# A change to a kernel

A Trainium2 kernel in raw Bass. Each change is traced through the code before it is run; then its result is given, and at the end why.

## The inputs

From the reference program:

~~~python
D_MODEL = 1024
BATCH = 1
SEQ = 256
DEPTH = 2
CHUNK = 64
MEM_LEN = 256
Q_BLOCK = 128
N_MIXERS = 2
DA_HEADS = 6
DA_HEAD_DIM = 64
DA_WIDTH = DA_HEADS * 2 * DA_HEAD_DIM
HG_HEADS = 6
HG_KEY_DIM = 128
HG_VAL_DIM = 128
HG_KEY_WIDTH = HG_HEADS * HG_KEY_DIM
HG_VAL_WIDTH = HG_HEADS * HG_VAL_DIM
MEM_HEADS = 4
MEM_HEAD_DIM = 64
MEM_WIDTH = MEM_HEADS * MEM_HEAD_DIM
MIX_WIDTH = DA_WIDTH + MEM_WIDTH
D_FF_DENSE = 2816
N_EXPERTS = 8
TOP_K = 2
D_FF_EXPERT = 3584
EPS = 1e-6
MASK_VALUE = -1e30
N_A = (DEPTH + 1) // 2
N_B = DEPTH // 2
F32 = jnp.float32
RET_HEADS = 4
RET_DK = 256
RET_DV = 512
RET_CHUNK = 128
MLA_HEADS = 8
MLA_NOPE = 128
MLA_ROPE = 64
MLA_V = 128
MLA_Q_RANK = 256
MLA_KV_RANK = 256
ATTN_Q_BLOCK = 128
MOBA_HEADS = 16
MOBA_DH = D_MODEL // MOBA_HEADS
MOBA_BLOCK = 256
MOBA_TOPK = 3
MOBA_Q_CHUNK = 32
ROPE_THETA = 10000.0
LN_EPS = 1e-5
RMS_EPS = 1e-6
NEG = -1e30
DN_ALPHA = (2.0 * DEPTH) ** 0.25
DN_BETA = (8.0 * DEPTH) ** -0.25
N_ODD = DEPTH // 2
def setup_inputs(seed=0):
    out = dict(first_inputs(seed))
    for name, value in second_inputs(seed + 1).items():
        if name != "x":
            out[name + "_2"] = value
    for name, value in third_inputs(seed + 2).items():
        if name != "x":
            out[name + "_3"] = value
    return out
def setup_inputs(seed=0):
    import zlib
    import numpy as np
    out = dict(_drawn_inputs(seed))
    spreads = {}
    factors = {'a_mem_norm': 8.0,
     'b_out_norm': 3.324,
     'b_mem_norm': 8.0,
     'q_norm_even_2': 8.0,
     'kv_norm_even_2': 8.0,
     'norm_post_3': 2.958,
     'mlstm_conv_b_3': 2.692}
    for name, (base, spread) in spreads.items():
        noise = np.random.default_rng([zlib.crc32(name.encode()), seed]).standard_normal(out[name].shape)
        drawn = base * np.exp(spread * noise) if base else spread * noise
        out[name] = __import__('jax').numpy.asarray(drawn.astype(out[name].dtype))
    for name, factor in factors.items():
        out[name] = (out[name] * factor).astype(out[name].dtype)
    return out
~~~

## The kernel

This version passes the check below. Parts that the changes do not touch are left out, as marked.

~~~python
from contextlib import ExitStack, contextmanager
import numpy as np
import concourse.bass as bass
from concourse import mybir
F32 = mybir.dt.float32
F32R = mybir.dt.float32r
I32 = mybir.dt.int32
U32 = mybir.dt.uint32
ACT = mybir.ActivationFunctionType
ALU = mybir.AluOpType
AX_X = mybir.AxisListType.X
ds = bass.ds
P = 128
S = 256
# ... lines 15 to 72 left out
    rows, at = [], {}
    def add(key, name, offset, n):
        at[key] = sum(r[2] for r in rows)
# ... lines 76 to 154 left out
def grouped_loads(w, nk, outer, inner, pick):
    def loads(p):
        out = []
        for kk in range(nk):
            rows = pick(w[kk * P:(kk + 1) * P, :], p)
            out.append((lambda slot, kk=kk: slot[:, kk * outer * inner:(kk + 1) * outer * inner]
# ... lines 161 to 165 left out
class Stream:
# ... lines 167 to 173 left out
        self.at = 0
# ... lines 175 to 198 left out
        m.bank, m.before = group % SLOTS, i + group // SLOTS
        m.halves = i * (per * r.parts) + (r.halves + j * r.parts)
# ... lines 201 to 230 left out
    def round_weights(self, act, m, halves=(0, 1)):
        k = self.k
        for h in halves[0:m.r.parts]:
# ... lines 234 to 245 left out
            k.nc.scalar.activation(self.part(k.w_hi, b, m), src, ACT.Copy).then_inc(k.hi_ready, 1)
    def rest_of_weights(self, dve, m, halves=(0, 1)):
        k = self.k
        for h in halves[0:m.r.parts]:
            dve.wait_ge(k.hi_ready, m.halves + (h + 1))
            b = (m.buffer + h) % 2
            src = m.r.part_view(k.ring[:, m.slot, :], m.j, h)
            k.nc.vector.tensor_tensor(self.part(k.w_lo, b, m), src, self.part(k.w_hi, b, m).bitcast(F32),
                                      ALU.subtract).then_inc(k.lo_ready, 1)
# ... lines 255 to 274 left out
    def each_with_next(self, eng, runs, prepare, body, side, evict_first=False):
# ... lines 276 to 280 left out
        for n, r in enumerate(runs):
# ... lines 282 to 301 left out
    def products(self, pe, m, by_chunk=False):
# ... lines 303 to 310 left out
        for h in range(max(r.parts, 1)):
            kind = r.kinds[h]
            if r.split:
                b = (m.buffer + h) % 2
                w_hi, w_lo = self.part(k.w_hi, b, m), self.part(k.w_lo, b, m)
                rounds = ((k.hi_ready, ((w_hi, src[0]), (w_hi, src[1]))), (k.lo_ready, ((w_lo, src[0]),)))
            else:
                rounds = ((None, ((k.ring[:, m.slot, 0:nk * width].rearrange("p (k c) -> p k c", k=nk), src),)),)
            for o in range(width // P if kind == "F" else r.tiles):
# ... lines 320 to 333 left out
                for n, c in ((n, c) for n in range(len(rounds)) for c in range(nk)):
# ... lines 335 to 342 left out
                    for i, (w, x) in enumerate(passes):
                        if r.kind == "R":
                            lhs, rhs = (k.w_hi, k.w_lo)[n][:, b, c * width:c * width + P], x[:, c, :]
# ... lines 346 to 359 left out
    def stage(self, name, side=None, extra=(), source=(), features=None, norm=False, heads=None,
# ... lines 361 to 368 left out
        with stage(k, name) as st:
# ... lines 370 to 388 left out
            def quads(q):
                return [(i, slice(4 * i, min(4 * i + 4, source[q][0].shape[1]))) for i in range(2)]
# ... lines 391 to 412 left out
            def _(pe):
                beside = steps.get("pe")
                turn_identity(k, first_turns, 7)
# ... lines 416 to 430 left out
                if last_turns and spare == "six":
                    turn_identity(k, last_turns, 6)
                elif last_turns and spare == "unused":
                    used = [self.place(runs[-1], 0, i).bank for i in range(2)]
                    turn_identity(k, last_turns, 2 * next(b for b in range(SLOTS) if b not in used))
                elif last_turns:
# ... lines 437 to 439 left out
                    turn_identity(k, last_turns, 2 * m.bank)
# ... lines 441 to 454 left out
def turn_identity(k, n, bank):
    for _ in range(n):
        k.nc.tensor.transpose(k.ps[:, bank, 0:P], k.ident[:, :], k.ident[:, :])
# ... lines 458 to 492 left out
        at = x[:, :, ds(p * 512, 512)]
# ... lines 494 to 550 left out
def layer_scales(k, st, halves, w_gain, w_bias, moments=True):
# ... lines 552 to 592 left out
    bank = k.stream.place(run_, 0, halves[1]).bank
# ... lines 594 to 690 left out
        transposed, dve_order = st.sem("transposed"), st.sem("dve_order")
# ... lines 692 to 766 left out
        root_ready, dve_order, scaled = st.sem("root_ready"), st.sem("dve_order"), st.sem("scaled")
# ... lines 768 to 869 left out
def head_steps(k, st, parts, gain, tmp, gate=None):
# ... lines 871 to 895 left out
    def sums():
        turn_identity(k, 6, 2 * taken[0])
# ... lines 898 to 905 left out
    def spread_scales():
        turn_identity(k, 12, 2 * taken[0])
# ... lines 908 to 914 left out
        turn_identity(k, 20, 2 * taken[0])
# ... lines 916 to 950 left out
def unit(scores, values, scale=1.0, mask=None, causal=False, n=S, factor=None, floor=False):
    u = Fields()
    u.scores, u.values, u.scale, u.mask, u.n, u.factor, u.floor = scores, values, scale, mask, n, factor, floor
    u.causal = causal
    u.tiles = [(1, 0, S), (0, S, P)] if causal else [(0, 0, n), (1, S, n)]
    u.blocks = [(0, P, 0, 0), (1, P, P, S)] if causal else \
        [(b, min(P, n - b * P), 0, b * S) for b in range(-(-n // P))]
    u.width = S + P if causal else len(u.blocks) * S
    return u
def attention(k, name, groups, work, last_turns=0, scaled=True):
    nc = k.nc
    units = []
    for g, (us, r0, dv, dst, gate) in enumerate(groups):
        for i, u in enumerate(us):
# ... lines 965 to 970 left out
    with stage(k, name) as st:
        scores_ready, neg_max_ready, exp_done = st.sem("scores_ready"), st.sem("neg_max_ready"), st.sem("exp_done")
        norms_ready, transposed, pt_ready = st.sem("norms_ready"), st.sem("transposed"), st.sem("pt_ready")
        values_done, out_read, dve_order = st.sem("values_done"), st.sem("out_read"), st.sem("dve_order")
# ... lines 975 to 977 left out
        def _(pe):
            for s in range(n_units + 3):
                if s < n_units:
# ... lines 981 to 983 left out
                    for t, at, n in u.tiles:
                        for i, (q, key) in enumerate(u.scores):
# ... lines 986 to 988 left out
                if 2 <= s <= n_units + 1:
                    m = s - 2
                    u = units[m][0]
                    if m == 0:
                        turn_identity(k, 18, 7)
# ... lines 994 to 1020 left out
            turn_identity(k, last_turns, 7)
# ... lines 1022 to 1175 left out
def swiglu(k, name, x, h_in, hidden, gated, raw, weight=None, extra=(), beside=None, features=None):
# ... lines 1177 to 1189 left out
        last = isinstance(e, int) and e == r.experts - 1
# ... lines 1191 to 1196 left out
    with stage(k, name) as st:
        silu_ready, product_ready, hidden_ready = st.sem("silu_ready"), st.sem("product_ready"), st.sem("hidden_ready")
# ... lines 1199 to 1217 left out
        def _(pe):
            for c in range(DC):
                turn(c)
            def expert(e):
                for c in range(per):
                    m = stream.place(r, e, c)
                    for h in range(2):
                        pe.wait_ge(k.lo_ready, m.halves + (h + 1))
                        b = (m.buffer + h) % 2
                        w_hi, w_lo = stream.part(k.w_hi, b, m), stream.part(k.w_lo, b, m)
                        if c < gu:
                            if h == 0 and later(e, c // 2):
                                pe.wait_ge(product_ready, e * gu + (c - 1))
                            passes = ((w_hi, h_in[0]), (w_hi, h_in[1]), (w_lo, h_in[0]))
                            for f in range(2):
                                for kk in range(DC):
                                    if c == 0 and h == 0 and f == 0:
                                        pe.wait_ge(features_split, kk + 1)
                                    for i, (w, src) in enumerate(passes):
                                        last = nc.tensor.matmul(k.ps[:, 2 * (c % 2) + h, f * S:(f + 1) * S],
                                                                w[:, kk, f * P:(f + 1) * P], src[:, kk, :],
                                                                start=(kk == 0 and i == 0),
                                                                stop=(kk == DC - 1 and i == 2))
                        else:
# ... lines 1242 to 1244 left out
                            passes = ((hidden[0], w_hi), (hidden[0], w_lo), (hidden[1], w_hi))
                            for f in range(rows):
                                for t in range(TT):
                                    for i, (src, w) in enumerate(passes):
# ... lines 1249 to 1254 left out
            turn_identity(k, 58, 3)
        @st.block.scalar
        def _(act):
            def expert(e):
                def panel(c):
                    if c < gu:
                        act.wait_ge(k.panel_used, e * per + (r.first + c + 1))
                        if later(e, c // 2):
                            act.wait_ge(product_ready, e * gu + (c - 1))
# ... lines 1264 to 1275 left out
        def _(dve):
            def expert(e):
                def panel(c):
                    if c < gu:
# ... lines 1280 to 1283 left out
                        nc.vector.tensor_tensor(raw[:, c % 2, :], gated[:, c % 2, :], k.ps[:, 2 * (c % 2) + 1, :],
                                                ALU.mult).then_inc(product_ready, 1)
                        dve.wait_ge(product_ready, e * gu + (c + 1))
# ... lines 1287 to 1312 left out
RANK_TILES = [2 if S * 2 // (r + 1) > P else 1 for r in range(EXPERTS)]
TWO_TILE_RANKS = sum(n == 2 for n in RANK_TILES)
TURNED_RANK = TWO_TILE_RANKS - 1
# ... lines 1316 to 1336 left out
    both = pair("picked_both", 14336, 16)[:, :, 0:TURNED_ROOM]
# ... lines 1338 to 1358 left out
    v.chosen, v.place, v.at, v.share = (a(20864 + 16 * i, 2, 8) for i in range(4))
    v.counts, v.ranks, v.order_f = (a(20928 + 8 * i, 1, 8)[:, 0, :] for i in range(3))
def routed_experts(k, v, x, final_gain):
# ... lines 1362 to 1373 left out
    def unit(e, c, t):
        return units[e] + c * per_panel[e] + t
# ... lines 1376 to 1385 left out
    def four(g):
        return g >= TWO_TILE_RANKS * PANELS
    def buffer(g, h):
        return 2 * ((g - TWO_TILE_RANKS * PANELS) % 2) + h if four(g) else h
    def high(g, h):
        b = buffer(g, h)
        return k.w_hi[:, (b + r.halves) % 2, :] if b < 2 else v.w_hi_more[b - 2]
    def low(g, h):
        b = buffer(g, h)
        return k.w_lo[:, (b + r.halves) % 2, :] if b < 2 else v.w_lo_more[b - 2]
# ... lines 1396 to 1405 left out
    def ahead_of(e):
        return 2 if e >= TWO_TILE_RANKS else 1
    def prepared(e, c):
        g = e * PANELS + c
        if e == TWO_TILE_RANKS and c == 0:
            return [g + 1, g + 2]
        return [g + ahead_of(e)] if g + ahead_of(e) < panels else []
    with stage(k, "experts") as st:
        dve_order, exp_ready, exps_done = st.sem("dve_order"), st.sem("exp_ready"), st.sem("exps_done")
# ... lines 1415 to 1419 left out
        silu_ready, product_ready = st.sem("silu_ready"), st.sem("product_ready")
# ... lines 1421 to 1434 left out
        def _(sp):
            sp.wait_ge(order_ready, 1)
            for e in range(EXPERTS):
                expert = sp.value_load(k.order[0:1, e:e + 1], min_val=0, max_val=EXPERTS - 1)
                for c in range(PANELS):
# ... lines 1440 to 1445 left out
                    for h in range(2):
                        cols = slice(h * (SLOT // 2), (h + 1) * (SLOT // 2))
                        if g >= SLOTS:
                            sp.wait_ge(k.lo_ready, r.halves + 2 * (g - SLOTS) + h + 1)
# ... lines 1450 to 1455 left out
            sp.wait_ge(final_loaded, 16)
        @st.block.tensor
        def _(pe):
            def pick(e):
                n = room(e)
                pe.wait_ge(one_hot_ready, gathered(e) + 1)
                if turned_rank(e - 1):
                    pe.wait_ge(hidden_ready, e * GATE_PANELS)
                for i, (d0, d1) in enumerate(fills(e)):
                    number = fills_before(e) + i
                    if i >= 3:
                        pe.wait_ge(picked_ready, number - 2)
                    for d in range(d0, d1):
                        for t in range(TT):
                            last = nc.tensor.matmul(k.ps[:, i % 3, (d - d0) * n:(d - d0 + 1) * n],
                                                    k.xn[:, t, d * P:(d + 1) * P], v.one_hot[:, t, 0:n],
                                                    start=(t == 0), stop=(t == TT - 1))
                    last.then_inc(picks_made, 1)
            def give_back(e):
                n = tiles(e)
                pe.wait_ge(y_ready, gathered(e) + 1)
                for t in range(TT):
                    for d in range(2):
                        for s in range(n):
                            for i, y in enumerate(v.y[n]):
                                last = nc.tensor.matmul(k.ps[:, 4 + 2 * t + d, :],
                                                        v.slots_of[:, s, t * P:(t + 1) * P],
                                                        y[:, s, d * 512:(d + 1) * 512], start=(s == 0 and i == 0),
                                                        stop=(s == n - 1 and i == 1))
                last.then_inc(returned, 1)
            def turn_one_hot(e):
                if turned_rank(e):
                    pe.wait_ge(up_summed, GATE_PANELS)
                    pe.wait_ge(rest_marked, 1)
                elif e > 0:
                    pe.wait_ge(hidden_ready, e * GATE_PANELS)
                for s in range(tiles(e)):
                    for t in range(TT):
                        last = nc.tensor.transpose(k.ps[:, 3, s * S + t * P:s * S + (t + 1) * P],
                                                   v.one_hot[:, t, s * P:(s + 1) * P], k.ident[:, :])
                last.then_inc(turned, 1)
            def turn_hidden(e, c):
                n = tiles(e)
                pe.wait_ge(product_ready, unit(e, c, n))
                if c == 0 and not whole(e):
                    pe.wait_ge(slots_ready, gathered(e) + 1)
                elif e or c:
                    pe.wait_ge(hidden_ready, e * GATE_PANELS + c)
                for j in range(2):
                    for t in range(n):
                        last = nc.tensor.transpose(k.ps[:, 3, (j * n + t) * P:(j * n + t + 1) * P],
                                                   v.gated[:, c % 2, t * S + j * P:t * S + (j + 1) * P],
                                                   k.ident[:, :])
                last.then_inc(transposed, 1)
            def gate_up_turned(e, c):
                g = e * PANELS + c
                banks = turned_banks(c)
                x_hi, _ = v.turned
                if c == 0:
                    pe.wait_ge(hidden_ready, e * GATE_PANELS)
                elif c == 1:
                    pe.wait_ge(up_summed, 1)
                elif c == 2:
                    pe.wait_ge(added, e)
                else:
                    pe.wait_ge(up_summed, c - 1)
                for h in range(2):
                    w_hi, w_lo = (w.rearrange("p (k n) -> p k n", k=4) for w in (high(g, h), low(g, h)))
                    pe.wait_ge(k.hi_ready, r.halves + 2 * g + h + 1)
                    for b in range(4):
                        for kk in range(4):
                            nc.tensor.matmul(k.ps[:, banks + b, 0:2 * TURNED_ROOM], w_hi[:, kk, b * P:(b + 1) * P],
                                             v.turned_both[:, 4 * h + kk, :, :], start=(h == 0 and kk == 0), stop=False)
                    pe.wait_ge(k.lo_ready, r.halves + 2 * g + h + 1)
                    for b in range(4):
                        for kk in range(4):
                            last = nc.tensor.matmul(k.ps[:, banks + b, 0:TURNED_ROOM], w_lo[:, kk, b * P:(b + 1) * P],
                                                    x_hi[:, 4 * h + kk, :], start=False, stop=(h == 1 and kk == 3))
                    last.then_inc(k.first_half_used if h == 0 else k.panel_used, 1)
            def gate_up(e, c):
# ... lines 1536 to 1557 stand in the diff
                pe.wait_ge(hidden_ready, e * GATE_PANELS + f0 // 2 + 2)
                if c == GATE_PANELS and turned_rank(e):
                    pe.wait_ge(up_summed, GATE_PANELS - 1)
                elif c == GATE_PANELS and e > 0:
                    pe.wait_ge(added, e)
                hidden = v.hidden_turned if turned_rank(e) else v.hidden[n]
                for h in range(2):
                    pe.wait_ge(k.lo_ready, r.halves + 2 * g + h + 1)
                    w_hi, w_lo = (w.rearrange("p (f n) -> p f n", f=2) for w in (high(g, h), low(g, h)))
                    for ff in range(2):
                        f = f0 + 2 * h + ff
                        for t in range(n):
                            at = slice(t * P, min((t + 1) * P, room(e)))
                            rows = at.stop - at.start
                            if turned_rank(e) and t == 1:
                                for d in range(2):
                                    cols = slice(d * 512, (d + 1) * 512)
                                    y = k.ps[:, 6 + d, :]
                                    both = lambda: nc.tensor.matmul(y[0:2 * REST, :], v.hidden_rest[:, f, :],
                                                                    w_hi[:, ff, cols], start=(f == 0), stop=(f == 27))
                                    if f == 0:
                                        both()
                                    last = nc.tensor.matmul(y[0:REST, :], hidden[0][:, f, at], w_lo[:, ff, cols],
                                                            start=False, stop=False)
                                    if f > 0:
                                        last = both()
                                continue
                            for d in range(2):
                                cols = slice(d * 512, (d + 1) * 512)
                                for i, (xs, w) in enumerate(((hidden[0], w_hi), (hidden[0], w_lo), (hidden[1], w_hi))):
                                    last = nc.tensor.matmul(k.ps[0:rows, 4 + 2 * t + d, :], xs[:, f, at], w[:, ff, cols],
                                                            start=(f == 0 and i == 0),
                                                            stop=(f == 4 * DOWN_PANELS - 1 and i == 2))
                    last.then_inc(k.first_half_used if h == 0 else k.panel_used, 1)
            turn_identity(k, 22, 7)
            pe.wait_ge(chosen_ready, 1)
            nc.tensor.matmul(k.ps[:, 0, 0:8], k.upper[:, :], v.chosen[:, 0, :], start=True, stop=True)
            nc.tensor.matmul(k.ps[:, 0, 8:16], k.ones[:, :], v.chosen[:, 0, :], start=True, stop=False)
            nc.tensor.matmul(k.ps[:, 0, 8:16], k.upper[:, :], v.chosen[:, 1, :], start=False, stop=True)
            nc.tensor.matmul(k.ps[:, 0, 16:24], k.ones[:, :], v.chosen[:, 0, :], start=True, stop=False)
            nc.tensor.matmul(k.ps[:, 0, 16:24], k.ones[:, :], v.chosen[:, 1, :], start=False,
                             stop=True).then_inc(places_ready, 1)
            turn_identity(k, 96, 7)
            for e in range(EXPERTS):
                if not whole(e):
                    pe.wait_ge(picked_ready, fills_before(e + 1))
                for c in range(GATE_PANELS):
                    if turned_rank(e):
                        gate_up_turned(e, c)
                    else:
                        gate_up(e, c)
                    if c == 0 and e > 0 and not whole(e - 1):
                        give_back(e - 1)
                    if turned_rank(e):
                        continue
                    if c > 0:
                        turn_hidden(e, c - 1)
                    elif not whole(e):
                        turn_one_hot(e)
                for c in range(GATE_PANELS, PANELS):
                    down(e, c)
                    if c == GATE_PANELS and turned_rank(e):
                        turn_one_hot(e)
                    elif c == GATE_PANELS:
                        turn_hidden(e, GATE_PANELS - 1)
                    if c == GATE_PANELS + 2 and e + 1 < EXPERTS and not whole(e + 1):
                        pick(e + 1)
            turn_identity(k, 20, 3)
            give_back(EXPERTS - 1)
            turn_identity(k, 72, 3)
        @st.block.scalar
        def _(act):
            def split(g, h):
                act.wait_ge(half_loaded[stream.place(r, 0, g).slot][h], 16 * (g // SLOTS + 1))
                buffer_free(act, g, h)
                if g == TWO_TILE_RANKS * PANELS + 1:
                    if h == 0:
                        act.wait_ge(k.panel_used, r.first + TWO_TILE_RANKS * PANELS)
                    else:
                        act.wait_ge(returned, gathered(TWO_TILE_RANKS))
                nc.scalar.activation(high(g, h), raw(g, h), ACT.Copy).then_inc(k.hi_ready, 1)
            def pick(e):
                n = room(e)
                for i, (d0, d1) in enumerate(fills(e)):
# ... lines 1642 to 1645 left out
            def hidden_parts(e, c):
                n = tiles(e)
                if turned_rank(e):
                    act.wait_ge(product_ready, unit(e, c, 1))
# ... lines 1650 to 1662 left out
            def silu(e, c):
# ... lines 1664 to 1668 left out
                for t in range(tiles(e)):
                    u = unit(e, c, t)
# ... lines 1671 to 1729 left out
        def _(dve):
            o = Order(dve, dve_order)
            def split(g, h):
                dve.wait_ge(k.hi_ready, r.halves + 2 * g + h + 1)
                nc.vector.tensor_tensor(low(g, h), raw(g, h), high(g, h).bitcast(F32),
                                        ALU.subtract).then_inc(k.lo_ready, 1)
# ... lines 1736 to 1749 left out
            def pick(e):
                n = room(e)
                hi, lo = picked(e)
                for i, (d0, d1) in enumerate(fills(e)):
# ... lines 1754 to 1757 left out
            def sums(e, c):
                parts = ((v.gate_sums[c % 2], gate_summed), (v.up_sums[c % 2], up_summed))
                for i, (out, done) in enumerate(parts):
# ... lines 1761 to 1763 left out
            def product(e, c):
                if turned_rank(e):
                    dve.wait_ge(up_summed, c + 1)
                    dve.wait_ge(silu_ready, unit(e, c, 1))
                    at = v.gated[:, c % 2, 0:2 * TURNED_ROOM].rearrange("p (f n) -> p f n", f=2)
                    nc.vector.tensor_tensor(v.products[c % 2], at, v.up_sums[c % 2], ALU.mult).then_inc(product_ready, 1)
                    return
                for t in range(tiles(e)):
                    u = unit(e, c, t)
                    at = v.gated[:, c % 2, t * S:(t + 1) * S]
                    dve.wait_ge(silu_ready, u + 1)
                    nc.vector.tensor_tensor(at, at, k.ps[:, u % 3, S:2 * S], ALU.mult).then_inc(product_ready, 1)
# ... lines 1776 to 1908 left out
def plan_block1(k, w):
# ... lines 1910 to 1930 left out
    for i, m in enumerate("ab"):
# ... lines 1932 to 1957 left out
def setup(k, w, c, v):
# ... lines 1959 to 1975 left out
    with stage(k, "setup") as st:
# ... lines 1977 to 1999 left out
        def _(act):
            for i, name in enumerate(("a_lam_q1", "a_lam_k1", "a_lam_q2", "a_lam_k2")):
# ... lines 2002 to 2021 left out
        def _(pe):
# ... lines 2023 to 2039 left out
            turn_identity(k, 54, 0)
# ... lines 2041 to 2085 left out
def memory_groups(k, qm, km, vm, cat):
    groups = []
    for h in range(MEM_HEADS):
        r = 64 * (h % 2)
        u = unit([(qm[r:r + 64, h // 2, :], km[r:r + 64, h // 2, :])],
# ... lines 2091 to 2093 left out
def hgrn_gates(k, v):
    nc = k.nc
    with stage(k, "hgrn_gates") as st:
        act_order, log_ready, keys_ready = st.sem("act_order"), st.sem("log_ready"), st.sem("keys_ready")
        transposed, dve_order = st.sem("transposed"), st.sem("dve_order")
# ... lines 2099 to 2111 left out
        def _(pe):
# ... lines 2113 to 2122 left out
            turn_identity(k, 30, 7)
# ... lines 2124 to 2136 left out
def hgrn_attention(k, v):
    nc = k.nc
    n = HEADS1 * TT
    with stage(k, "hgrn_attention") as st:
        sums_ready, exp_done, decayed = st.sem("sums_ready"), st.sem("exp_done"), st.sem("decayed")
        scores_done, attn_ready = st.sem("scores_done"), st.sem("attn_ready")
        out_ready, out_read, dve_order = st.sem("out_ready"), st.sem("out_read"), st.sem("dve_order")
# ... lines 2144 to 2149 left out
        def _(pe):
# ... lines 2151 to 2190 left out
            turn_identity(k, 22, 0)
# ... lines 2192 to 2242 left out
def block1(k, w, c, v):
# ... lines 2244 to 2249 left out
    for h in range(HEADS1):
        us = []
        for m in range(2):
            r = 64 * m
            us.append(unit([(v.qk[r:r + 64, h, :], v.qk[r:r + 64, 6 + h, :])],
# ... lines 2255 to 2408 left out
def even_steps(k, st, w, v):
    tables, tables_ready = rotation_tables(k, st, w, v)
    pieces = [(x[:, 4 * (i % 2):4 * (i % 2) + 4, :], i) for i, x in enumerate((v.rq, v.rq, v.rk, v.rk))]
    steps = rotation(k, st, pieces, k.pair_rot, v.cos[:, 0:2, :], v.sin[:, 0:2, :], v.turned, 6, tables_ready)
    return {"act": tables["act"], "pe": steps["pe"], "dve": {**tables["dve"], **steps["dve"]}}
def odd_steps(k, st, v):
    pieces = [(x[:, 4 * (i % 2):4 * (i % 2) + 4, :], i) for i, x in enumerate((v.q2, v.q2, v.k2, v.k2))]
# ... lines 2416 to 2421 left out
    halves = v.mq_mkv.rearrange("p (h g) n -> p h g n", h=2)
# ... lines 2423 to 2576 left out
def block2(k, w, c, v, extra=()):
# ... lines 2578 to 2583 left out
    for h in range(MLA_HEADS):
        r = 64 * (h % 2)
        u = unit([(v.qn[:, h, :], v.kn[:, h, :]), (v.qpe[r:r + 64, h // 2, :], v.kpe[r:r + 64, 0, :])],
# ... lines 2587 to 2593 left out
    for h in range(MOBA_HEADS):
        r = 64 * (h % 2)
        u = unit([(v.q2[r:r + 64, h // 2, :], v.k2[r:r + 64, h // 2, :])],
# ... lines 2597 to 2604 left out
def plan_block3(k, w):
# ... lines 2606 to 2666 left out
    s.add([run("F", w["w_branch_3"][b], 0, pair[1:], gated(b), on="dve", count=2, pieces=lambda p, b=b: b)
           for b, pair in enumerate(v.branches)])
# ... lines 2669 to 2678 left out
    steps, at = {}, 0
# ... lines 2680 to 2684 left out
def causal_conv(k, st, x_pad, out, taps, key, work, rounds, counts, bias=None, ready=None):
    n = out.shape[1]
    engine, sems = k.nc.vector, {}
# ... lines 2688 to 2690 left out
    position = {tc: i for i, tc in enumerate(order)}
# ... lines 2692 to 2722 left out
    act_order, dve_order = st.sem("act_order"), st.sem("dve_order")
# ... lines 2724 to 2766 left out
def mlstm(k, v):
    nc, f = k.nc, lstm_fields(k, v)
    den, pos, neg_stab, neg_m = f.den, f.pos, f.neg_stab, f.neg_m
    with stage(k, "mlstm") as st:
        exp_done = st.sem("exp_done")
        dve_order, scores_ready, probs_ready = st.sem("dve_order"), st.sem("scores_ready"), st.sem("probs_ready")
# ... lines 2773 to 2815 left out
        def _(dve):
            o = Order(dve, dve_order)
            for h in range(LSTM_HEADS):
                dve.wait_ge(scores_ready, h + 1)
                dve.wait_ge(exp_done, h + 1)
                at = slice(2 * h, 2 * h + 2)
# ... lines 2822 to 2850 left out
    for engine, more in decay_steps(k, st, v).items():
# ... lines 2852 to 2858 left out
def wide_norm(k, st, x, heads, per, out, tmp, gain, gate, shift=None, eps=1e-5):
# ... lines 2860 to 2924 left out
    def gate_silu():
        for half in range(2):
            at = slice(4 * half, 4 * half + 4)
# ... lines 2928 to 2931 left out
def glu_steps(k, st, v):
# ... lines 2933 to 2937 left out
    def multiply(p):
# ... lines 2939 to 2941 left out
        at = slice(4 * p, 4 * p + 4)
# ... lines 2943 to 3045 left out
def gated_end(k, st, v, out):
# ... lines 3047 to 3064 left out
    def gain(half):
        evicted(nc.vector, half)
        at = slice(half * 512, (half + 1) * 512)
# ... lines 3068 to 3093 left out
def block3(k, w, c, v, out):
# ... lines 3095 to 3107 left out
    for h in range(NSA_HEADS):
        g, q = h // (NSA_HEADS // NSA_GROUPS), v.cq[:, h, :]
        us = [unit([(q, v.kc[:, 0, g * N_CMP:(g + 1) * N_CMP])], lambda b, g=g: v.vc[0:N_CMP, g, :], P ** -0.5,
                   mask=cmp_mask, n=N_CMP, factor=v.g3[:, :, 3 * h], floor=True)]
        for i, (keys, vals) in enumerate(((v.ks, v.vs), (v.kw, v.vw))):
            us.append(unit([(q, keys[:, g, :])], lambda b, g=g, vals=vals: vals[:, b, g * P:(g + 1) * P], P ** -0.5,
# ... lines 3114 to 3121 left out
def build(nc, w, c, out, parts=(1, 2, 3)):
# ... lines 3123 to 3127 left out
    k.w_hi, k.w_lo = sb("w_hi", [P, 2, SLOT // 2], F32R), sb("w_lo", [P, 2, SLOT // 2], F32R)
# ... lines 3129 to 3155 left out
    k.ps = nc.alloc_psum_tensor("ps", [P, 8, 512], F32)
# ... lines 3157 to 3159 left out
    k.hi_ready, k.lo_ready = nc.alloc_semaphore("hi_ready"), nc.alloc_semaphore("lo_ready")
# ... lines 3161 to 3212 left out
~~~

## The check

Each version is built for the chip and then run in the instruction-level simulator with its race detector on. The run must end, and the outputs must be finite and agree with the reference within bounds. A version can fail by a data race, a semaphore race, a deadlock, NaN or inf, wrong values, a read of memory that it has not written, or a refusal by the build. The simulator fills memory that was never written with NaN and refuses most reads of bytes that still belong to an earlier tile.

## Change 1, to the kernel above

~~~diff
--- before.py
+++ after.py
@@ -1536,22 +1536,26 @@
                 g, n = e * PANELS + c, tiles(e)
                 x_hi, x_lo = picked(e)
                 for h in range(2):
-                    if h or e != TWO_TILE_RANKS or c != 1:
-                        pe.wait_ge(k.lo_ready, r.halves + 2 * g + h + 1)
                     w_hi, w_lo = (w.rearrange("p (k n) -> p k n", k=4) for w in (high(g, h), low(g, h)))
+                    if h == 0 and e == TWO_TILE_RANKS and c == 1:
+                        u = unit(e, c, 0)
+                        pe.wait_ge(product_ready, u - 2)
+                        turn_identity(k, 32, u % 3)
+                    pe.wait_ge(k.hi_ready if g else k.lo_ready, r.halves + 2 * g + h + 1)
                     for t in range(n):
                         u = unit(e, c, t)
                         if h == 0 and u >= 3:
                             pe.wait_ge(product_ready, u - 2)
-                        if h == 0 and e == TWO_TILE_RANKS and c == 1:
-                            turn_identity(k, 32, u % 3)
-                            pe.wait_ge(k.lo_ready, r.halves + 2 * g + 1)
                         for kk in range(4):
-                            at = slice(t * P, (t + 1) * P)
-                            for i, (xs, w) in enumerate(((x_hi, w_hi), (x_hi, w_lo), (x_lo, w_hi))):
-                                last = nc.tensor.matmul(k.ps[:, u % 3, :], xs[:, 4 * h + kk, at], w[:, kk, :],
-                                                        start=(h == 0 and kk == 0 and i == 0),
-                                                        stop=(h == 1 and kk == 3 and i == 2))
+                            for i, xs in enumerate((x_hi, x_lo)):
+                                nc.tensor.matmul(k.ps[:, u % 3, :], xs[:, 4 * h + kk, t * P:(t + 1) * P], w_hi[:, kk, :],
+                                                 start=(h == 0 and kk == 0 and i == 0), stop=False)
+                    pe.wait_ge(k.lo_ready, r.halves + 2 * g + h + 1)
+                    for t in range(n):
+                        u = unit(e, c, t)
+                        for kk in range(4):
+                            last = nc.tensor.matmul(k.ps[:, u % 3, :], x_hi[:, 4 * h + kk, t * P:(t + 1) * P],
+                                                    w_lo[:, kk, :], start=False, stop=(h == 1 and kk == 3))
                     last.then_inc(k.first_half_used if h == 0 else k.panel_used, 1)
             def down(e, c):
                 g, n, f0 = e * PANELS + c, tiles(e), 4 * (c - GATE_PANELS)
~~~

### Trace

1. The hunk, in diff order.
- The `lo_ready` wait at the head of each half of `gate_up` goes, as does its exception for expert `TWO_TILE_RANKS`, panel 1.
- For that panel, the `product_ready` wait and the 32 identity transposes into bank `u % 3` move above the tile loop.
- Each half now waits `k.hi_ready if g else k.lo_ready` at `r.halves + 2g + h + 1`.
- The tile loop issues only the `w_hi` products, with `x_hi` and `x_lo`, into `k.ps[:, u % 3, :]`.
- A `lo_ready` wait follows, then a second tile loop with `x_hi` times `w_lo`. The increment of `first_half_used` or `panel_used` stays on the last matmul.

2. Constants. `RANK_TILES` tests `512 // (r + 1) > 128`: 512, 256 and 170 give 2 tiles, and 128 gives 1. So `TWO_TILE_RANKS` is 3 and `TURNED_RANK` is 2. `f == 27` with four f per down panel gives 7 down panels. The gate width of 2 * 3584, in panels of 512, gives 14 gate panels, so PANELS is 21. Experts 0 and 1 use `gate_up` with n = 2, expert 2 uses `gate_up_turned`, and experts 3 to 7 use `gate_up` with n = 1.

3. Does `hi_ready` count as `lo_ready` does? In this stage ACT writes `high(g, h)` with `.then_inc(k.hi_ready, 1)`. DVE waits `r.halves + 2 * g + h + 1` on it before writing `low(g, h)`. For g = 1, h = 0 the threshold is r.halves + 3, the third half. `gate_up_turned` already has PE wait on the same formula. So the new wait means that `high(g, h)` is written, and DVE itself relies on the same mapping.

4. Who guards `w_lo`? The second loop follows `pe.wait_ge(k.lo_ready, r.halves + 2 * g + h + 1)`. For g = 0 that repeats the first wait; for g = 64, h = 1 it is r.halves + 130. Each `w_lo` read comes after the increment of the DVE subtract that writes it.

5. Can `w_hi` or `w_lo` be overwritten early, now that the hi products run before the lo split is known to be done? The reuse signal is `last.then_inc(...)`, on the final lo matmul of the half. The Trainium skill says that matmuls start and complete in program order, so the signal covers the hi matmuls too. PE has passed the `lo_ready` wait before that matmul, so the signal also covers DVE's read of `high(g, h)`. The body of `buffer_free` is left out, but the events it can wait on carry at least the same meaning.

6. What else did the removed wait order? `x_lo`, first. For experts that are not whole, PE does `pe.wait_ge(picked_ready, fills_before(e + 1))` before any panel, so every fill is complete. For a whole expert 0 the operands come from elsewhere. At g = 0 both halves still wait `lo_ready` at r.halves + 1 and + 2, the old values. From g = 1 on PE already stands past those, so the operand reads stay ordered as before.

7. PSUM first trips. At g = 0, u = 0 and 1 write banks 0 and 1. Bank 0 earlier held the places sums that DVE reads; the unchanged `lo_ready` wait of g = 0 stands before it, so that ordering does not change. At g = 1, u = 2 writes bank 2 with no product wait, under `hi_ready` only. Is bank 2 in use by another engine? PE's printed opening touches only banks 7 and 0, so no printed reader of bank 2 in this stage exists. For u = 3, bank 0, the wait is `product_ready` 1, which is unit 0 read and multiplied by DVE; the product also waits on that unit's silu.

8. Middle trip, e = 0, c = 5: u = 10 and 11, banks 1 and 2. The waits are `product_ready` 8 and 9, which cover units 7 and 8, the last holders of those banks. In half 1 no wait is needed, since the sums are still open. The two tiles never share a bank, so their groups do not clear each other.

9. Accumulation flags. Tile t starts with `start=True` at h = 0, kk = 0, i = 0. The 7 remaining hi matmuls and 4 lo matmuls of half 0 use False, then half 1 adds 12, with `stop` on the last lo one at kk = 3. Does a start fall after partial sums in the same bank? The only start for a tile is its first matmul, and the other tile's start clears another bank. All 24 products are still present: hi·hi, lo·hi and hi·lo for eight chunks. Only the fp32 order changes.

10. Special panel, e = 3, c = 1, g = 64. The order is now the product wait u - 2, 32 transposes, then `hi_ready` r.halves + 129. Unit u - 3 is the last holder of bank `u % 3`, likely, and both the old and the new code wait for it before the transposes. Their data is overwritten by the real start. The loop's second product wait has the same value and passes. In half 1 no transposes occur, because the condition names h == 0.

11. Deadlock? ACT's half (64, 1) waits `returned` at `gathered(3)`. PE issues `give_back(2)` after `gate_up(3, 0)`, before `gate_up(3, 1)`. Elsewhere the same set of waits must be met before the half's only increment; the new order adds no increment that anything needs between them. The product wait of tile 1, u - 1, concerns panel c - 1, whose matmuls PE has finished. No cycle appears.

12. Could silu read a bank before the lo products arrive? Its wait lines are left out, but PE's only signals in `gate_up` are the half and panel increments, both after the lo loop. `panel_used` rises once per panel, after both tiles, so completion keeps its meaning. Is `hi_ready` raised by several engines here? The printed stage raises it from ACT alone, in order, and nothing clears it.

13. Weighing. No printed line shows a fault. The riskiest new access is PE reading `high(g, h)` and `x_lo` without `lo_ready`. It is closed by the `hi_ready` threshold, by `picked_ready` for picked operands, and by the retained `lo_ready` wait at g = 0. Unseen buffer waits leave a small remainder of doubt. The forecast is a pass.

Verdict before the run: it passes the check (chance of passing: 88 in 100).

### Result

The version passed the check. It also gave the right result on a Trainium2 chip.

## Why change 1 passed

A near version failed with a data race:

~~~text
PsumBankConflict: PSUM bank conflict (core 0): PE WRITE(ps) and the earlier DVE READ(ps) both use PSUM bank 0, partitions 0-31, and nothing orders them: the earlier instruction is DVE instruction #475 and engine PE is only synchronized with DVE instructions through #474.
Prior Instruction I-17584 : DVE TensorTensor out=[dt.float32@arena_set+20880:[[21250, 128], [1, 16]]] in=[dt.float32@arena_set+20864:[[21250, 128], [1, 16]], dt.float32@ps_set:[[4096, 128], [1, 16]]] op=AluOpType.mult  update:S[dve_order]++1
[cut]
~~~

From that version to this one:

~~~diff
--- before.py
+++ after.py
@@ -1542,5 +1542,5 @@
                         pe.wait_ge(product_ready, u - 2)
                         turn_identity(k, 32, u % 3)
-                    pe.wait_ge(k.hi_ready, r.halves + 2 * g + h + 1)
+                    pe.wait_ge(k.hi_ready if g else k.lo_ready, r.halves + 2 * g + h + 1)
                     for t in range(n):
                         u = unit(e, c, t)
~~~

The easiest place to break is the first panel, g = 0. PE writes the place counts into bank 0 (`nc.tensor.matmul(k.ps[:, 0, 0:8], ...)` and the matmuls after it), and DVE reads them back. Unit 0 then starts in `k.ps[:, u % 3, :]`, bank 0 again, with no `product_ready` wait because `u >= 3` is false. `hi_ready` comes from ACT after its copy and does not follow DVE's reading of the counts.

Before its first `w_hi` products the near version waited only on `k.hi_ready`, with `lo_ready` waited on after them, and the message shows the gap: a PE write to bank 0 against DVE #475, a `mult` of arena offset 20864 with PSUM into offset 20880. These are the offsets of `v.chosen` and `v.place`. PE was synchronized with DVE only through #474.

`k.hi_ready if g else k.lo_ready` restores an increment made by DVE's subtract, for panel 0 only. The pass implies that this increment follows #475 in DVE's order; the lines that place it are left out. Later panels inherit the ordering, since PE has already passed that wait. They can start on `w_hi` early because `w_lo` has its own later `lo_ready` wait, and reuse of the banks waits on `product_ready`.

The deciding rule is that two engines on one PSUM bank and quadrant must be ordered. It comes from the Trainium skill's PSUM page and from the message.

The trace in hindsight. The forecast was right. Step 7 decided it: it names the counts in bank 0, DVE as their reader, and the g = 0 `lo_ready` wait standing before unit 0. Step 13 ranks the reads of `high(g, h)` and `x_lo` as riskiest instead, though the near run shows that bank 0 was the tight spot.

Step 7 is false where it says "no printed reader of bank 2 in this stage exists". `product` reads `k.ps[:, u % 3, S:2 * S]`, which is bank 2 for u = 2, 5, 8 and so on. What holds is that none of those reads precedes unit 2.

Steps 5 and 12 rested on left-out lines of `buffer_free` and `silu`, and step 6 on the undisclosed `whole`. Step 10's "Unit u - 3 is the last holder of bank `u % 3`" is not shown by the printed code: unit u - 3 belongs to the turned expert, whose panels write four banks from `turned_banks(c)`, and `pick` also writes banks `i % 3`; the bodies of `turned_banks` and `fills` are left out. The pass settles the doubts of steps 5, 6 and 12 for this version; it does not show which unit last held the bank.

To carry over. When a PE wait is moved from a semaphore that DVE raises to one that ACT raises, check which earlier DVE reads of the same PSUM bank the old wait also ordered, first of all at the first trip, where the loop's reuse wait is skipped.
